# A change to a kernel

A Trainium2 kernel in raw Bass. Each change is traced through the code before it is run; then its result is given, and at the end why.

## The inputs

From the reference program:

~~~python
D_MODEL = 1024
BATCH = 1
SEQ = 512
DEPTH = 2
DEC_BATCH = 8
DEC_SEQ = 8
PAST_LEN = 2048
PAGE_SIZE = 128
N_MIXERS = 2
N_ATTN_LAYERS = (DEPTH + N_MIXERS - 1) // N_MIXERS
N_REC_LAYERS = DEPTH // N_MIXERS
N_HEADS = 16
QK_NOPE = 64
QK_ROPE = 32
V_HEAD = 64
Q_LORA = 512
KV_LORA = 256
ROPE_THETA = 10000.0
SOFTMAX_SCALE = (QK_NOPE + QK_ROPE) ** -0.5
Q_BLOCK = 128
LRU_WIDTH = D_MODEL
N_LRU_BLOCKS = 8
LRU_BLOCK = LRU_WIDTH // N_LRU_BLOCKS
LRU_C = 8.0
REC_CONV_W = 4
D_FF = 3 * D_MODEL
FFN_CONV_W = 3
EPS = 1e-6
kernel_name = "hybrid_mla_rglru_convffn_step"
~~~

The reference program's inputs, by name, type and shape:

~~~text
x_prompt: float32 [1, 512, 1024]
x_sample: float32 [8, 8, 1024]
cache_ckv: float32 [1, 160, 128, 256]
cache_krope: float32 [1, 160, 128, 32]
page_table: int32 [8, 16]
state_lru_h: float32 [1, 8, 1024]
state_lru_conv: float32 [1, 8, 3, 1024]
state_ffn_conv: float32 [2, 8, 2, 3072]
norm_mix: float32 [2, 1024]
norm_ffn: float32 [2, 1024]
attn_w_down: float32 [1, 1024, 800]
attn_g_q_lora: float32 [1, 512]
attn_w_uq: float32 [1, 512, 1536]
attn_g_kv_lora: float32 [1, 256]
attn_g_qn: float32 [1, 64]
attn_g_qr: float32 [1, 32]
attn_g_kn: float32 [1, 64]
attn_g_kr: float32 [1, 32]
attn_w_uk: float32 [1, 256, 16, 64]
attn_w_uv: float32 [1, 256, 16, 64]
attn_w_o: float32 [1, 1024, 1024]
rec_w_in: float32 [1, 1024, 2048]
rec_conv_w: float32 [1, 4, 1024]
rec_conv_b: float32 [1, 1024]
rec_w_a: float32 [1, 8, 128, 128]
rec_b_a: float32 [1, 8, 128]
rec_w_i: float32 [1, 8, 128, 128]
rec_b_i: float32 [1, 8, 128]
rec_lambda: float32 [1, 1024]
rec_w_out: float32 [1, 1024, 1024]
ffn_w_up: float32 [2, 1024, 6144]
ffn_conv_w: float32 [2, 3, 3072]
ffn_conv_b: float32 [2, 3072]
ffn_w_down: float32 [2, 3072, 1024]
~~~

## The kernel

This version passes the check below. Parts that the changes do not touch are left out, as marked.

~~~python
from contextlib import ExitStack
import concourse.bass as bass
from concourse import mybir
F32 = mybir.dt.float32
F32R = mybir.dt.float32r
I32 = mybir.dt.int32
BF16 = mybir.dt.bfloat16
ALU = mybir.AluOpType
ACT = mybir.ActivationFunctionType
AX = mybir.AxisListType
P = 128
D = 1024
DC = D // P
TP, NB, TS = 512, 8, 8
TN = NB * TS
T = TP + TN
HT = T // 2
NH, DN, DR, DV = 16, 64, 32, 64
# ... lines 19 to 25 left out
RW, FW = 4, 3
# ... lines 27 to 37 left out
UQ_CHUNK = [0, 8, 1, 2, 9, 3, 10, 4, 5, 11, 6, 7]
# ... lines 39 to 47 left out
RING, LEAD = 4, 2
R0, R1, XN, AP_ = 0, 9216, 17280, 26496
ARENA = 35136
A_UK, A_CKV, A_OT, A_V, A_QC, A_P = 0, 5120, 8576, 13184, XN, AP_
# ... lines 52 to 56 left out
def build(nc, I, O):
    with ExitStack() as ctx:
# ... lines 59 to 64 left out
        raw = sb("raw", [P, RING, 1024])
        wlo = nc.alloc_sbuf_tensor_at("wlo", [P, RING, 1024], F32R, offset=raw_at)
        whi = sb("whi", [P, RING, 1024], F32R)
# ... lines 68 to 70 left out
        arena = sb("arena", [P, ARENA])
# ... lines 72 to 96 left out
        def f32(v):
            return v.bitcast(F32)
# ... lines 99 to 114 left out
        xn_hi = area(XN, DC, T, dt=F32R)
        xn_lo = area(XN + DC * T, DC, T, dt=F32R)
# ... lines 117 to 119 left out
        w_hi, w_lo, w_lh, w_used = sem("w_hi"), sem("w_lo"), sem("w_lh"), sem("w_used")
        acc_free = [sem(f"acc_free{i}") for i in range(2)]
        block = ctx.enter_context(nc.Block())
        def load_tile(sp, t, src, it=0):
            if t >= RING:
                sp.wait_ge(w_used, t - RING + 1 + 4 * it)
            if t == UK0 + 1 + RING:
                sp.wait_ge(w_lo, UK0 + 2)
            sp.dma_start(raw[:, t % RING, :].rearrange("p (k n) -> p k n", n=P), src).then_inc(w_loaded[t % 4], 16)
        def split_hi(act, t, it=0):
            act.wait_ge(w_loaded[t % RING], loaded(t) + 16 * it)
            if t >= RING:
                act.wait_ge(w_used, t - RING + 1 + 4 * it)
            act.copy(whi[:, t % RING, :], raw[:, t % RING, :]).then_inc(w_hi, 1)
        def split_hi_half(act, t, h):
            if h == 0:
                act.wait_ge(w_loaded[t % RING], loaded(t))
                act.wait_ge(w_used, t - RING + 1)
            c = slice(512 * h, 512 * h + 512)
            ins = act.copy(whi[:, t % RING, c], raw[:, t % RING, c])
            if h:
                ins.then_inc(w_hi, 1)
        def split_lo_half(pool, t, h):
            if h == 0:
                pool.wait_ge(w_hi, t + 1)
            c = slice(512 * h, 512 * h + 512)
            ins = pool.tensor_tensor(wlo[:, t % RING, c], raw[:, t % RING, c], f32(whi[:, t % RING, c]), ALU.subtract)
            ins.then_inc(w_lo if h else w_lh, 1)
        def split_lo(pool, t, it=0):
# ... lines 149 to 154 stand in the diff
                pe.matmul(o, wh, b, start=False, stop=False, skip_group_check=resumed)
            for o, a in zip(out, xh):
                mm = pe.matmul(o, wl, a, start=False, stop=last, skip_group_check=resumed)
            return mm
        def halves(v):
            return [v[:, 0:HT], v[:, HT:T]]
        def acc(p):
            return [ps[:, 2 * p, 0:HT], ps[:, 2 * p + 1, 0:HT]]
        def tile_product(pe, t, a, xh, xl, it=0, at=0, kn=8, ready=None, part=None):
            if t:
                pe.wait_ge(w_lo, t + 1 + 4 * it)
            if a >= 2:
                pe.wait_ge(acc_free[a % 2], a // 2 + 2 * it)
            wh = whi[:, t % RING, :].rearrange("p (k n) -> p k n", n=P)
            wl = wlo[:, t % RING, :].rearrange("p (k n) -> p k n", n=P)
            both = ready or kn < 8 or part
            for h in (slice(0, 2),) if both else (slice(0, 1), slice(1, 2)):
                for k in part or range(kn):
                    if ready:
                        ready(k)
                    mm = product(pe, acc(a % 2)[h], wh[:, at + k, :], wl[:, at + k, :],
                                 halves(xh[:, k, :])[h], halves(xl[:, k, :])[h], k == 0, k == kn - 1)
            return mm
        def low_last_product(pe, t, a, xh, xl, ready=None, part=range(8), out=None, low=None):
            pe.wait_ge(w_hi, t + 1)
            if out is None:
                pe.wait_ge(acc_free[a % 2], a // 2)
            wh = whi[:, t % RING, :].rearrange("p (k n) -> p k n", n=P)
            wl = wlo[:, t % RING, :].rearrange("p (k n) -> p k n", n=P)
            out = out or acc(a % 2)
            turns = (slice(0, 2),) if ready else (slice(0, 1), slice(1, 2))
            for g in turns:
                for k in part:
                    if ready:
                        ready(k)
                    for o, h, l in zip(out[g], halves(xh[:, k, :])[g], halves(xl[:, k, :])[g]):
                        pe.matmul(o, wh[:, k, :], h, start=k == 0, stop=False)
                        pe.matmul(o, wh[:, k, :], l, start=False, stop=False)
            low = part if low is None else low
            if low:
                pe.wait_ge(w_lo, t + 1)
            for g in turns:
                for k in low:
                    for o, h in zip(out[g], halves(xh[:, k, :])[g]):
                        mm = pe.matmul(o, wl[:, k, :], h, start=False, stop=k == 7)
# ... lines 200 to 204 left out
        class Chain:
            def __init__(self, eng, s, base=0):
                self.eng, self.s, self.n = eng, s, base
            def __call__(self, ins):
                ins.then_inc(self.s, 1)
# ... lines 210 to 214 left out
        n_ln = sem("n_ln")
        n_rs = sem("n_rs")
        n_hi = sem("n_hi")
        n_lo = sem("n_lo")
# ... lines 219 to 221 left out
        def norm_high(act, i, c):
            act.activation(xn_hi[:, c, :], xT[:, c, :], ACT.Copy, scale=gain(i, c)).then_inc(n_hi, 1)
# ... lines 224 to 228 left out
        def norm_chunk_dve(dve, i, c):
            dve.wait_ge(n_hi, DC * i + c + 1)
            dve.scalar_tensor_tensor(out=xn_lo[:, c, :], in0=xT[:, c, :], scalar=gain(i, c),
                                     in1=f32(xn_hi[:, c, :]), op0=ALU.mult, op1=ALU.subtract).then_inc(n_lo, 1)
# ... lines 233 to 249 left out
        def norm_ready(pe, i):
            return lambda k: pe.wait_ge(n_lo, DC * i + k + 1)
        def add_x(dve, t, d, bank=None):
            dve.wait_ge(w_used, t + 1)
# ... lines 254 to 315 left out
        def input_sums(pe):
            pe.wait_ge(xt_ev, 3)
            for i in range(XTOK):
                n = P if i < 4 else TN
                pe.wait_ge(x_dg1, i + 1)
                mm = pe.matmul(ps[:, 6 + i // 4, (i % 4) * P:(i % 4) * P + n], ones[0:n, :], diag[0:n, i, 0:n],
                               start=True, stop=True)
            mm.then_inc(n_ss, 1)
# ... lines 324 to 331 left out
        def input_root(act):
            act.wait_ge(n_ss, 1)
            act.activation(rs[0][:, 0:TP], ps[:, 6, :], ACT.Ln, bias=EPS, scale=1.0 / D)
            act.activation(rs[0][:, TP:T], ps[:, 7, 0:TN], ACT.Ln, bias=EPS, scale=1.0 / D).then_inc(n_ln, 1)
            act.wait_ge(n_ln, 1)
# ... lines 337 to 372 left out
        d_f, d_hi, d_lo, d_ch = sem("d_f"), sem("d_hi"), sem("d_lo"), sem("d_ch")
# ... lines 374 to 387 left out
                pe.wait_ge(d_ln, 1)
            n = P if c < 6 else DR
            ones_product(pe, bank, ones[0:n, 0:n], src[0:n, :], n=n).then_inc(d_ss, 1)
        def down_add(pool, c):
            pool.wait_ge(d_sq, c + 1)
            if c in (2, 3):
# ... lines 394 to 415 stand in the diff
            pe.wait_ge(s_cst, 16)
            ones_product(pe, 6, rotm[0:DR, 0:DR], krw[0:DR, 1, :], n=DR).then_inc(kr_rot, 1)
        def rows_out(pe, a, blocks):
            pe.wait_ge(d_f, 6)
            pe.wait_ge(kr_ok, 1)
            pe.wait_ge(acc_free[a % 2], a // 2)
# ... lines 422 to 431 left out
        def down_act(act):
            for t in range(7):
                split_hi(act, t + LEAD)
# ... lines 435 to 455 left out
        def down_low(dve, c):
            dve.wait_ge(d_hi, c + 1)
            hi, lo = (cq_hi[:, c, :], cq_lo[:, c, :]) if c < 4 else (ckv_hi[:, c - 4, :], ckv_lo[:, c - 4, :])
            dve.tensor_tensor(lo, down_dst(c), f32(hi), ALU.subtract).then_inc(d_lo, 1)
        def down_evacuate(dve, t):
            dve.wait_ge(w_used, t + 1)
# ... lines 462 to 523 left out
        def load_uq(sp, t):
            sp.wait_ge(w_used, t - RING + 1)
# ... lines 526 to 535 left out
        def load_latent(sp, t, name, k):
            sp.wait_ge(w_used, t - RING + 1)
            if t - RING in (UK0, UK0 + 1):
                sp.wait_ge(w_lo, t - RING + 1)
            sp.dma_start(raw[:, t % RING, :], I[name][0, k * P:(k + 1) * P].rearrange("p h d -> p (h d)"))\
              .then_inc(w_loaded[t % RING], 16)
        def uk_high(act, k):
            t = UK0 + k
            act.wait_ge(w_loaded[t % RING], loaded(t))
            act.copy(uk[:, 0, k, 0:768], raw[:, t % RING, 0:768])
            act.copy(uk[:, 0, k, 896:1152], raw[:, t % RING, 768:1024]).then_inc(w_hi, 1)
        def uk_low(pool, k):
            t = UK0 + k
            pool.wait_ge(w_hi, t + 1)
            pool.tensor_tensor(uk[:, 1, k, 0:768], raw[:, t % RING, 0:768], f32(uk[:, 0, k, 0:768]), ALU.subtract)
            pool.tensor_tensor(uk[:, 1, k, 896:1152], raw[:, t % RING, 768:1024], f32(uk[:, 0, k, 896:1152]),
                               ALU.subtract).then_inc(w_lo, 1)
        def uk_turn(pe, k, a):
            t = UK0 + k
            pe.wait_ge(w_loaded[t % RING], loaded(t))
# ... lines 556 to 559 left out
            mm.then_inc(w_used, 1)
        def uk_turned(act, k, a):
            act.wait_ge(w_used, UK0 + k + 1)
# ... lines 563 to 583 left out
        def uq_pe(pe):
            for p in range(12):
                mm = tile_product(pe, UQ_TILE[p], UQ_ACC[p], cq_hi, cq_lo, at=4 * (p % 2), kn=4,
                                  ready=(lambda k: pe.wait_ge(d_lo, k + 1)) if p == 0 else None)
                mm.then_inc(w_used if p % 2 else u_half, 1)
# ... lines 589 to 638 left out
        def uq_evacuate(dve, p):
            a = UQ_ACC[p]
            if p % 2:
                dve.wait_ge(w_used, UQ_TILE[p] + 1)
# ... lines 643 to 648 left out
        def uq_finish(dve, p):
# ... lines 650 to 652 left out
            if c < 8:
                for k in range(2):
                    r = slice(DN * k, DN * k + DN)
                    ins = dve.scalar_tensor_tensor(out=qc[0:DN, 2 * c + k, :], in0=qraw[r, p % 2, :],
                                                   scalar=smallg[r, G_QNS:G_QNS + 1], in1=rs[p % 2][r, :],
                                                   op0=ALU.mult, op1=ALU.mult)
                ins.then_inc(u_f, 1)
# ... lines 660 to 674 left out
        def uq_place(eng, q):
            r = ROPES.index(q)
            eng.wait_ge(u_ch, 3 * r + 2)
            for k in range(4):
                part = slice(DR * k, DR * k + DR)
                ins = eng.tensor_tensor(qc[DN:DN + DR, 4 * (UQ_CHUNK[q] - 8) + k, :], qt[0][part, :], qt[1][part, :], ALU.add)
            ins.then_inc(u_ch, 1)
# ... lines 682 to 711 left out
        def value_block(pe, i):
            if i == 0:
                pe.wait_ge(w_lo, UV0 + 2)
# ... lines 715 to 745 left out
        def values_pe(pe):
# ... lines 747 to 757 left out
            pe.transpose(ps[0:n, 0, 0:P], ckv[:, 0, TP:T], ident).then_inc(w_used, 2)
            pe.transpose(ps[0:n, 0, P:2 * P], ckv[:, 1, TP:T], ident)
            pe.transpose(ps[0:n, 0, KL:KL + DR], krw_rope[:, TP:T], ident[0:DR, 0:DR]).then_inc(on_ps, 1)
# ... lines 761 to 768 left out
        def values_dve(dve):
            key_evacuate(dve, 0)
            uq_done(dve, 11)
            for odd in range(2):
                pick = lambda v: v.rearrange("p (h o) t -> p h o t", o=2)[:, :, odd, :]
                ins = dve.tensor_scalar(pick(qs[DN * odd:DN * odd + DN, :, :]), pick(qc[0:DN, :, TP:T]),
                                        smallg[0:DN, G_KN:G_KN + 1], None, ALU.mult)
            ins.then_inc(qs_ok, 1)
            value_kept(dve, dve.tensor_copy, 2, v_dve)
            value_kept(dve, dve.tensor_copy, 3, v_dve)
            for k in range(4):
                ins = dve.tensor_copy(kcat[DN:DN + DR, k, :], krw_rope[:, :])
            ins.then_inc(k_rope, 1)
# ... lines 782 to 791 left out
            for j in range(4):
                dve.wait_ge(qa_hi, j + 1)
                dve.tensor_tensor(head_turn(qabs[1], j), ps[:, QA_BANK[j], :].rearrange("p (h b t) -> p b h t", h=8, b=NB),
                                  f32(head_turn(qabs[0], j)), ALU.subtract).then_inc(qa_lo, 1)
# ... lines 796 to 820 left out
        def key_pair(pe, j):
            if j >= 1:
                pe.wait_ge(k_ln, j)
            else:
                pe.wait_ge(w_lo, UK0 + 2)
# ... lines 826 to 844 left out
        def key_norm(dve, j):
# ... lines 846 to 848 left out
            for k in range(2):
                r = slice(DN * k, DN * k + DN)
                ins = dve.scalar_tensor_tensor(out=kcat[0:DN, (2 * j + k) % 4, :], in0=kflat[j][r, :],
                                               scalar=smallg[r, G_KN:G_KN + 1], in1=rs[0][r, :],
                                               op0=ALU.mult, op1=ALU.mult)
            ins.then_inc(k_cat, 1)
# ... lines 855 to 864 left out
        def new_scores(pe, h):
            if h == 8:
                pe.wait_ge(p_nev, 1)
            pe.matmul(ps[0:TN, 7, (h % 8) * TN:(h % 8 + 1) * TN], kcat[0:96, h % 4, TP:T], qc[0:96, h, TP:T],
# ... lines 869 to 877 left out
        def attend(pe, heads):
# ... lines 879 to 881 left out
            for kb in range(4):
                for h in heads:
                    r = slice(DV * (h % 2), DV * (h % 2) + DV)
                    mm = pe.matmul(ps[r, 6, kb * P:TP], vals[:, kb, h * DV:(h + 1) * DV], pT[h % 4][:, kb, kb * P:TP],
# ... lines 886 to 937 left out
        def prompt_dve(dve):
            for u in range(UNITS + 1):
# ... lines 940 to 949 left out
                    m = (v % 4 + 1) * P
                    dve.wait_ge(p_exp, v + 1)
                    dve.reciprocal(cols[:, 8 + v % 4:9 + v % 4], cols[:, 4 + v % 4:5 + v % 4]).then_inc(p_inv, 1)
                    dve.wait_ge(p_inv, v + 1)
                    dve.tensor_scalar(pr[v % 4][:, 0:m], pr[v % 4][:, 0:m], cols[:, 8 + v % 4:9 + v % 4], None,
                                      ALU.mult).then_inc(p_ok, 1)
# ... lines 956 to 962 stand in the diff
                    if u in (32, UNITS - 1):
                        new_block(dve, 0 if u == 32 else 1)
                    if u == 32:
                        dve.memset(cpg[:, 0:PAGES, KL:KL + 1], 1.0).then_inc(s_init, 1)
            lo_dve(dve, 0, 0, 0)
            query_low(dve, 0, 0, True)
            outputs(dve, 7)
        def outputs(dve, j):
# ... lines 971 to 973 left out
            dve.tensor_copy(oT[:, j, 0:TP], ps[:, 6, :]).then_inc(p_oev, 1)
        def new_block(dve, g):
            dve.wait_ge(p_n, 8 * g + 8)
            for b in range(NB):
                ins = dve.tensor_tensor(snew[0:TN, b, g * 64:(g + 1) * 64].rearrange("p (h t) -> p h t", h=8),
                                        ps[0:TN, 7, :].rearrange("p (h b t) -> p b h t", h=8, b=NB)[:, b],
                                        nmask[:, b * TS:(b + 1) * TS].unsqueeze(1).to_broadcast([TN, 8, TS]), ALU.add)
            ins.then_inc(p_nev, 1)
# ... lines 982 to 1014 left out
        def page_load(sp, b, par, i, free):
# ... lines 1016 to 1019 left out
            elif (free and i >= 4) or i >= 8 or (par and not free):
# ... lines 1021 to 1126 left out
        def query_low(dve, b, par, first):
# ... lines 1128 to 1134 left out
            dve.tensor_tensor(qr_s[DR:2 * DR, par, :], snew[DN:DN + DR, bass.ds(b, 1), :].rearrange("p a q -> p (a q)"),
                              f32(qr_s[2 * DR:3 * DR, par, :]), ALU.subtract).then_inc(q_lo, 1)
# ... lines 1137 to 1180 left out
        def lo_dve(dve, b, par, i):
# ... lines 1182 to 1187 left out
            dve.tensor_tensor(ct_all(ct_lo, i), ps[:, 4 - i % 2, 0:n], f32(ct_all(ct_hi, i)), ALU.subtract).then_inc(t_lo, 1)
# ... lines 1189 to 1200 left out
        def group_pool(pool, b, g):
# ... lines 1202 to 1208 left out
            pool.tensor_tensor(dst, a_sb[g % 2].rearrange("p a (h t) -> p (a h) t", t=TS),
                               ssq[:, g % 2, :].unsqueeze(2).to_broadcast([P, 4 * NH, TS]), ALU.mult).then_inc(g_s1, 1)
        LO_PAGES = [3, 4, 6, 7, 14, 15]
        def sample_pool(pool):
            rope_pool(pool, 0, 0)
            for n in range(PAGES * NB):
# ... lines 1215 to 1224 left out
                if n // PAGES == LAST and n % PAGES in LO_PAGES:
# ... lines 1226 to 1228 left out
                    pool.wait_ge(w_lo, WO0 + m // 2 + 1) if m % 2 else pool.wait_ge(w_lh, m // 2 + 4)
# ... lines 1230 to 1245 left out
        def tail_dve(dve, b, par, i):
# ... lines 1247 to 1257 left out
            if 6 <= i <= 9:
# ... lines 1259 to 1261 left out
                dve.tensor_tensor(v, v, mb.unsqueeze(1).to_broadcast([P, len(PARTS[i - 6]), HQ]),
                                  ALU.subtract).then_inc(x_sub, 1)
# ... lines 1264 to 1268 left out
            if i == 15:
                dve.wait_ge(x_ct, b + 1)
                for k in range(2):
                    ins = dve.tensor_copy(ctxT[:, k, :, bass.ds(b * TS, TS)],
                                          ps[:, 7, k * P:(k + 1) * P].rearrange("p (h t) -> p h t", t=TS))
                ins.then_inc(x_cev, 1)
# ... lines 1275 to 1336 left out
        def wo_first(pe, d, ks):
            if ks[0] == 0:
                pe.wait_ge(w_lo, WO0 + d + 1)
# ... lines 1340 to 1345 left out
            wh, wl = wo_tile(d)
# ... lines 1347 to 1349 left out
        def wo_second(pe, d):
            if d >= 2:
                pe.wait_ge(acc_free[(WO0 + d) % 2], (WO0 + d + AOFF) // 2)
            wh, wl = wo_tile(d)
# ... lines 1354 to 1359 left out
        def wo_both(pe, d):
            pe.wait_ge(w_lo, WO0 + d + 1)
            pe.wait_ge(acc_free[(WO0 + d) % 2], (WO0 + d + AOFF) // 2)
            wh, wl = wo_tile(d)
# ... lines 1364 to 1370 left out
        def prompt_low(pool, c):
            pool.wait_ge(o_pl, 2 * c + 1)
            pool.tensor_tensor(o1_lo[:, c, 0:HT], oT[:, c, 0:HT], f32(o1_hi[:, c, :]), ALU.subtract).then_inc(o_pl, 1)
        def wo_add(dve, d):
            t = WO0 + d
            dve.wait_ge(w_used, t + 1)
# ... lines 1377 to 1402 left out
        def sample_dve(dve):
# ... lines 1404 to 1417 left out
            dve.tensor_copy(oT[:, :, TP:T], ps[:, 6, :].rearrange("p (c t) -> p c t", c=DC)).then_inc(o_ev, 1)
            for c in range(DC):
                dve.wait_ge(d_hi, c + 7)
                dve.tensor_tensor(o2_lo[:, c, :], oT[:, c, HT:T], f32(o2_hi[:, c, :]), ALU.subtract).then_inc(d_lo, 1)
# ... lines 1422 to 1461 left out
        def attention_out_pe(pe):
            for d in range(DC):
                (wo_second if d < 4 else wo_both)(pe, d).then_inc(w_used, 1)
        def rec_out_pe(pe):
# ... lines 1466 to 1473 left out
            low_last_product(pe, OUT0, OUT0 + AOFF, h_hi, h_lo, part=last, ready=chunk_ready).then_inc(w_used, 1)
            low_last_product(pe, OUT0 + 1, OUT0 + 1 + AOFF, h_hi, h_lo, part=last).then_inc(w_used, 1)
            low_last_product(pe, OUT0 + 2, OUT0 + 2 + AOFF, h_hi, h_lo, part=last, out=third, low=range(DC)).then_inc(w_used, 1)
            states_pe(pe)
            for d in range(3, DC):
                low_last_product(pe, OUT0 + d, OUT0 + d + AOFF, h_hi, h_lo).then_inc(w_used, 1)
# ... lines 1480 to 1490 left out
        S = {k: sem(f"f_{k}") for k in ("nat", "par", "parev", "conv", "silu", "h", "ch", "tail", "tailev", "store")}
# ... lines 1492 to 1534 left out
        def pair_sum(dve, l, t0, s, p, i):
# ... lines 1536 to 1539 left out
            if i == 0:
                dve.wait_ge(w_loaded[t % RING], loaded(t) + 16 * it)
                dve.wait_ge(w_loaded[(t + 1) % RING], loaded(t + 1) + 16 * it)
                dve.tensor_tensor(s_raw[b][:, 0, :], a21, a22, ALU.add).then_inc(f_sum, 1)
            elif i == 1:
                dve.tensor_tensor(a21, a11, a21, ALU.subtract).then_inc(f_sum, 1)
            elif i == 2:
                dve.wait_ge(f_sum, SUM0 + 4 * n + 1)
                dve.tensor_tensor(s_raw[b][:, 1, :], s_raw[b][:, 0, :], a11, ALU.subtract).then_inc(f_sum, 1)
            else:
                dve.wait_ge(f_sum, SUM0 + 4 * n + 3)
                dve.tensor_tensor(s_raw[b][:, 2, :], a12, s_raw[b][:, 1, :], ALU.subtract).then_inc(f_sum, 1)
# ... lines 1552 to 1574 left out
        def pair_low(pool, l, t0, s, p):
# ... lines 1576 to 1581 left out
            def sum_low(i):
                pool.tensor_tensor(s_lo_op[b][:, i, :], s_raw[b][:, i, :], f32(s_hi(b, i)), ALU.subtract).then_inc(f_lo, 1)
            def half_low(half, u, s_):
                pool.tensor_tensor(half(wlo, u), half(raw, u), f32(half(whi, u)), ALU.subtract).then_inc(s_, 1)
            def second_low(u):
                pool.wait_ge(w_hi, u + 1 + 4 * it)
                half_low(second_half, u, w_lo)
            pool.wait_ge(f_sum, SUM0 + 4 * n + 3)
            pool.wait_ge(w_hi, t + 1 + 4 * it)
# ... lines 1591 to 1599 left out
            pool.wait_ge(w_hi, t + 2 + 4 * it)
# ... lines 1601 to 1604 left out
        def pair_product(pe, bank, wh, wl, op, ks, first, last, resumed=True, low=None):
            wh, wl = wh.rearrange("p (k n) -> p k n", n=P), wl.rearrange("p (k n) -> p k n", n=P)
# ... lines 1607 to 1620 left out
        def eight_pe(pe, l, t0, s, p):
            t, it, n = pair_of(l, t0, s, p)
            every = range(HK)
            for i in range(2):
                u, x, y = t + i, 2 - 2 * i, 3 - 2 * i
                left, right = [first_half(v, u) for v in (whi, wlo)], [second_half(v, u) for v in (whi, wlo)]
                pe.wait_ge(w_hi, u + 1 + 4 * it)
                pe.wait_ge(acc_free[1 - i], (u + AOFF) // 2 + 2 * it)
                pair_product(pe, x, *left, B11, every, True, True, False, (w_lo, u + 1 + 4 * it)).then_inc(f_ps, 1)
# ... lines 1630 to 1632 left out
                pair_product(pe, x, *right, B22, every, False, True).then_inc(w_used, 1)
        def eight_add(dve, l, t0, s, p, norm):
            t, it, n = pair_of(l, t0, s, p)
            for i in range(2):
# ... lines 1637 to 1640 left out
                dve.wait_ge(w_used, t + i + 1 + 4 * it)
# ... lines 1642 to 1644 left out
        def pair_pe(pe, l, t0, s, p, between=None):
# ... lines 1646 to 1664 left out
            pe.wait_ge(w_hi, t + 1 + 4 * it)
# ... lines 1666 to 1681 left out
            if p == 0:
# ... lines 1683 to 1685 left out
                pair_product(pe, y, *a12, B21, late, False, True, False).then_inc(w_used, 1)
# ... lines 1687 to 1695 left out
            pe.wait_ge(w_hi, t + 2 + 4 * it)
# ... lines 1697 to 1702 left out
            if p:
                if b == 0:
                    pe.wait_ge(*acc_0)
                pair_product(pe, y, *a12, B21, every, True, True, False, a12_low).then_inc(w_used, 1)
            added(3 if apart(l, s, p) else 5 if b == 0 else 4)
            pair_product(pe, x, *a22, T4, every, False, True, True, a22_low).then_inc(w_used, 1)
        def add(dve, p, i, j, bank, sem_=None):
            v = xT[:, 2 * p + i, j * HT:(j + 1) * HT]
            ins = dve.tensor_tensor(v, v, ps[:, bank, 0:HT], ALU.add)
            if sem_:
                ins.then_inc(sem_, 1)
# ... lines 1714 to 1719 left out
        def pair_add(dve, l, t0, s, p, norm):
# ... lines 1721 to 1742 left out
            def right():
                dve.wait_ge(w_used, t + 1 + 4 * it)
# ... lines 1745 to 1769 left out
            dve.wait_ge(w_used, t + 2 + 4 * it)
# ... lines 1771 to 1804 left out
        def ffn_pe(pe, l, t0, i):
            def up(s, r, first):
                for j in range(2):
                    t = t0 + 2 * j
                    it = s * 6 + r
                    tile_product(pe, t, t + AOFF, xn_hi, xn_lo, it,
                                 ready=norm_ready(pe, i) if first and j == 0 else None).then_inc(w_used, 1)
# ... lines 1812 to 1818 left out
                    tile_product(pe, t + 1, t + AOFF + 1, xn_hi, xn_lo, it).then_inc(w_used, 1)
# ... lines 1820 to 1924 left out
        def ffn_dve(dve, l, t0, nxt):
# ... lines 1926 to 1931 left out
            def up(s, r):
                R = (l * THIRDS + s) * 4 + r
                for j in range(2):
# ... lines 1935 to 1943 left out
                    dve.wait_ge(w_used, t + 1 + 4 * it)
# ... lines 1945 to 1953 left out
                    dve.wait_ge(w_used, t + 2 + 4 * it)
# ... lines 1955 to 1969 left out
            def first_operands(R, r):
                hi, rw, lo = t_hi_op[:, r, :, :], t_raw[r], t_lo_op[r]
                dve.tensor_tensor(rw[:, T1, :], hf[:, 0, HT:T], hf[:, 0, 0:HT], ALU.subtract).then_inc(f_raw, 1)
# ... lines 1973 to 1975 left out
                dve.tensor_tensor(lo[:, T1, :], rw[:, T1, :], f32(hi[:, T1, :]), ALU.subtract).then_inc(S["h"], 1)
            def second_operands(s, R, r):
                hi, rw, lo = t_hi_op[:, r, :, :], t_raw[r], t_lo_op[r]
                dve.tensor_tensor(rw[:, T3, :], hf[:, 1, HT:T], hf[:, 0, HT:T], ALU.subtract).then_inc(f_raw, 1)
# ... lines 1980 to 1982 left out
                dve.tensor_tensor(rw[:, T4, :], hf[:, 1, 0:HT], rw[:, T2, :], ALU.subtract).then_inc(f_raw, 1)
# ... lines 1984 to 1986 left out
                dve.tensor_tensor(lo[:, B21:B22 + 1, :], hf[:, 1, :].rearrange("p (a n) -> p a n", a=2),
                                  f32(hi[:, B21:B22 + 1, :]), ALU.subtract).then_inc(S["h"], 1)
                dve.wait_ge(f_cast, 4 * R + 4)
                dve.tensor_tensor(lo[:, T3:T4 + 1, :], rw[:, T3:T4 + 1, :], f32(hi[:, T3:T4 + 1, :]),
                                  ALU.subtract).then_inc(S["h"], 1)
# ... lines 1992 to 2030 left out
        XP = RW - 1
        XW = TP + XP
        XS = XP + TS
        XB = XW + NB * XS
        XC = XB - XP
        xrb = area(R1, 2, XB)
# ... lines 2037 to 2044 left out
        mm_ = [rs[2], area(A_P + 5120, T)]
        HL = (1 + NB) * (1 + XP)
        hl = area(A_P, DC, HL)
# ... lines 2048 to 2053 left out
        r_c1, r_sc, r_q = sem("r_c1"), sem("r_sc"), sem("r_q")
        r_conv, r_hi, r_lo, r_ga, r_gi, r_ta, r_ti, r_a, r_m, r_y, r_ge, r_yh, r_yl = (
            sem("r_conv"), sem("r_hi"), sem("r_lo"), sem("r_ga"), sem("r_gi"), sem("r_ta"), sem("r_ti"),
            sem("r_a"), sem("r_m"), sem("r_y"), sem("r_ge"), sem("r_yh"),
            sem("r_yl"))
# ... lines 2059 to 2082 left out
        def xr_t(n):
            return REC0 + (2 * n - 1 if n else 0)
        def gb_t(n):
            return REC0 + (2 * n + 2 if n < DC - 1 else 2 * n + 1)
# ... lines 2087 to 2099 left out
        def rec_gates(pe, n):
# ... lines 2101 to 2104 left out
            for g, (bank, free) in enumerate(gates):
                if n >= 1:
                    pe.wait_ge(free, n)
                for i, h in enumerate(halves(xch[:, n % 2, :])):
# ... lines 2109 to 2111 left out
            for g, (bank, free) in enumerate(gates):
                for i, l in enumerate(halves(xcl[:, n % 2, :])):
                    mm = pe.matmul(ps[:, bank + i, 0:HT], gw[:, g, 0, n, :], l, start=False, stop=True)
                mm.then_inc((r_ga, r_gi)[g], 1)
        def rec_pe(pe):
            for n in range(DC + 1):
                if n < DC:
                    t = xr_t(n)
                    low_last_product(pe, t, t + AOFF, xn_hi, xn_lo, ready=norm_ready(pe, 2) if n == 0 else None)\
                        .then_inc(w_used, 1)
# ... lines 2122 to 2124 left out
                if n == 1:
                    pe.wait_ge(n_ln, 3)
                if n > 1:
                    rec_gates(pe, n - 1)
                t = gb_t(n - 1)
                low_last_product(pe, t, t + AOFF, xn_hi, xn_lo).then_inc(w_used, 1)
# ... lines 2131 to 2134 left out
        def rec_gates_act(act, n):
# ... lines 2136 to 2140 left out
            if n >= 2:
                act.wait_ge(r_sc, n - 1)
# ... lines 2143 to 2151 left out
            act.activation(mm_[n % 2], aa[n % 2], ACT.Square).then_inc(r_a, 1)
# ... lines 2153 to 2155 left out
        def rec_cast(act, n):
            act.wait_ge(r_conv, n + 1)
            src, dst = prompt_new(xcv[:, n % 2, :], 0), xch[:, n % 2, :]
            act.copy(dst[:, 0:TP], src[0])
            act.copy(dst[:, TP:T].rearrange("p (b t) -> p b t", t=TS), src[1]).then_inc(r_hi, 1)
        def rec_act(act):
            for n in range(DC + 3):
                if n < DC:
                    split_hi(act, xr_t(n) + LEAD)
# ... lines 2165 to 2169 left out
                if n % 2 and n >= 3:
                    for m in rec_pair(n - 3):
                        t = gb_t(m)
# ... lines 2173 to 2177 left out
                if n == DC + 1:
                    split_hi(act, OUT0 + LEAD)
                if 1 <= n <= DC:
                    split_hi(act, gb_t(n - 1) + LEAD)
                if n < DC:
                    t = xr_t(n)
                    act.wait_ge(acc_free[t % 2], (t + AOFF) // 2 + 1)
                    if n >= 2:
                        act.wait_ge(r_lo, n - 1)
# ... lines 2187 to 2192 stand in the diff
                    rec_gates_act(act, n - 1)
                if n < DC - 1:
                    rec_cast(act, n)
                if n % 2 == 0 and 2 <= n <= DC:
                    for m in rec_pair(n - 2):
                        act.wait_ge(r_m, m + 1)
                        act.activation(mm_[m % 2], mm_[m % 2], ACT.Sqrt, scale=-1.0).then_inc(r_q, 1)
        def rec_new(v):
            return v[:, TP:T].rearrange("p (b t) -> p b t", t=TS)
        def rec_conv(dve, n, ch):
            t = xr_t(n)
            buf, out = xrb[:, n % 2, :], xcv[:, n % 2, 0:XC]
            if n >= 2:
                dve.wait_ge(r_conv, n - 1)
            ch(dve.tensor_copy(buf[:, XW:XB].rearrange("p (b t) -> p b t", t=XS)[:, :, 0:XP],
                               rpar[:, n, R_CS:R_CS + NB * XP].rearrange("p (b w) -> p b w", b=NB)))
# ... lines 2209 to 2217 stand in the diff
                                               scalar=rpar[:, n, R_CW + k:R_CW + k + 1], in1=out,
                                               op0=ALU.mult, op1=ALU.add)
                if k < RW - 1:
                    ch(ins)
            ins.then_inc(r_conv, 1)
        def rec_input(dve, n):
# ... lines 2224 to 2226 left out
            dve.scalar_tensor_tensor(out=v[:, 0:TP], in0=v[:, 0:TP], scalar=1.0, in1=xp_, op0=ALU.add, op1=ALU.mult)
            dve.scalar_tensor_tensor(out=rec_new(v), in0=rec_new(v), scalar=1.0, in1=xs_, op0=ALU.add, op1=ALU.mult)
            dve.wait_ge(r_a, 2 * n + 2)
            dve.scalar_tensor_tensor(out=mm_[n % 2], in0=mm_[n % 2], scalar=1.0, in1=th, op0=ALU.add,
                                     op1=ALU.mult).then_inc(r_m, 1)
        def rec_scan(dve, n, ch):
            a, v, m = aa[n % 2], ri[n % 2], mm_[n % 2]
            dve.wait_ge(r_q, n + 1)
            ch(dve.scalar_tensor_tensor(out=v, in0=v, scalar=0.5, in1=m, op0=ALU.mult, op1=ALU.mult))
            a0, b0 = rec_new(a)[:, :, 0:1], rec_new(v)[:, :, 0:1]
            h0 = rpar[:, n, R_H:R_H + NB].unsqueeze(2)
            ch(dve.tensor_tensor(cols[:, 16:24].unsqueeze(2), a0, h0, ALU.mult))
# ... lines 2239 to 2244 stand in the diff
        def rec_branch(dve, n):
            t = gb_t(n)
            dve.wait_ge(w_used, t + 1)
            dve.tensor_tensor(two(gl[:, n % 2, :]), pair(t % 2), two(rs[0]), ALU.mult).then_inc(acc_free[t % 2], 1)
        def rec_join(dve, n):
            dve.wait_ge(r_ge, n + 1)
            if n >= 2:
                dve.wait_ge(r_yl, n - 1)
            dve.tensor_tensor(yh[:, n % 2, :], mm_[n % 2], gl[:, n % 2, :], ALU.mult).then_inc(r_y, 1)
        def rec_low(eng, n):
            eng.wait_ge(r_yh, n + 1)
            eng.tensor_tensor(h_lo[:, n, :], yh[:, n % 2, :], f32(h_hi[:, n, :]), ALU.subtract).then_inc(r_yl, 1)
        def rec_dve(dve, ch):
            ch(dve.memset(xrb[:, :, 0:XP], 0.0))
            dve.wait_ge(n_rs, 3)
            for n in range(DC + 2):
# ... lines 2261 to 2263 left out
                    rec_conv(dve, n, ch)
                if n % 2 and n >= 3:
                    for m in rec_pair(n - 3):
                        rec_scan(dve, m, ch)
                if n < DC - 1:
# ... lines 2269 to 2274 stand in the diff
                    for m in range(DC - 4, DC - 2):
# ... lines 2276 to 2288 stand in the diff
                    pool.wait_ge(r_m, DC)
                if n < DC:
                    pool.wait_ge(r_hi, n + 1)
                    src, hi, lo = prompt_new(xcv[:, n % 2, :], 0), f32(xch[:, n % 2, :]), xcl[:, n % 2, :]
# ... lines 2293 to 2299 stand in the diff
        def gw_pool(pool):
            for g in range(2):
                pool.wait_ge(res_h, g + 1)
                pool.tensor_tensor(gw[:, g, 1, :, :].rearrange("p a b -> p (a b)"), gw_raw[:, g, :],
                                   f32(gw[:, g, 0, :, :]).rearrange("p a b -> p (a b)"), ALU.subtract)\
                    .then_inc(res_l, 1)
        def states_pe(pe):
            for c in range(DC):
                mm = pe.transpose(ps[0:HL, 6 + c // 4, (c % 4) * P:(c % 4 + 1) * P], hl[:, c, :], ident)
            mm.then_inc(rp_ps, 1)
        def states_dve(dve):
            dve.wait_ge(rp_ps, 2)
            dve.tensor_copy(hn[0:HL, :].rearrange("p (a b) -> p a b", a=2), ps[0:HL, 6:8, :]).then_inc(rp_ev, 1)
        def rec_store(sp):
# ... lines 2314 to 2316 left out
            sp.dma_start(O["lru_conv_prompt"][0, 0], hn[1 + NB:1 + NB + XP, :]).then_inc(s_onat, 16)
            for w in range(XP):
                row = 1 + NB + XP + w * NB
# ... lines 2320 to 2432 left out
        def _(pool):
            pool.wait_ge(w_hi, 1)
            for c in range(0, 1024, 256):
                pool.tensor_tensor(wlo[:, 0, c:c + 256], raw[:, 0, c:c + 256], f32(whi[:, 0, c:c + 256]), ALU.subtract)\
                    .then_inc(w_lh if c < 768 else w_lo, 1)
            for t in range(1, UK0):
                split_lo(pool, t)
                if t - LEAD in (1, 2, 3, 5):
                    down_add(pool, t - LEAD)
            for k in range(2):
                uk_low(pool, k)
            for t in range(UQ_TILE[11], WO0):
                split_lo(pool, t)
            pool.wait_ge(w_lo, WO0)
# ... lines 2447 to 2449 left out
            split_lo(pool, WO0 + 3)
            for d in range(DC):
                if d >= 4 - LEAD:
                    split_lo(pool, WO0 + d + LEAD)
# ... lines 2454 to 2457 left out
            ffn_pool(pool, 1, FFN1, None)
        @block.scalar
        def _(act):
            for i in (1, 3):
                load_x(act, i)
            act.preload_act_table_set("natural_log_exp_and_others")
# ... lines 2464 to 2475 stand in the diff
            uq_act(act)
            values_act(act)
            prompt_act(act)
            sample_act(act)
            proj_act(act, WO0, 1, WO0 + 3)
            ffn_act(act, 0, FFN0, 1, 2)
            rec_act(act)
            proj_act(act, OUT0, 3, OUT0 + LEAD)
# ... lines 2484 to 2521 left out
_OUTS = [("y_prompt", (1, TP, D)), ("y_sample", (NB, TS, D)), ("ckv_prompt", (1, 1, TP, KL)),
         ("krope_prompt", (1, 1, TP, DR)), ("ckv_sample", (1, NB, TS, KL)), ("krope_sample", (1, NB, TS, DR)),
# ... lines 2524 to 2526 left out
def constants():
# ... lines 2528 to 2540 left out
    ok = (j[:, None] // TS == j[None, :] // TS) & (j[:, None] <= j[None, :])
    c[:TN, C_NM:C_NM + TN] = np.where(ok, 0.0, NEG)
    pos = np.concatenate([np.arange(TP), PAGES * PAGE + np.arange(TN) % TS]).astype(np.float32)
# ... lines 2544 to 2554 left out
    arrays, I, O = {}, {}, {}
# ... lines 2556 to 2558 left out
        I[name] = nc.dram_tensor(f"in_{name}", a.shape, _mybir.dt.from_np(a.dtype), kind="ExternalInput").ap()
# ... lines 2560 to 2564 left out
~~~

## The check

Each version is built for the chip and then run in the instruction-level simulator with its race detector on. The run must end, and the outputs must be finite and agree with the reference within bounds. A version can fail by a data race, a semaphore race, a deadlock, NaN or inf, wrong values, a read of memory that it has not written, or a refusal by the build. The simulator fills memory that was never written with NaN and refuses most reads of bytes that still belong to an earlier tile.

## Change 1, to the kernel above

~~~diff
--- before.py
+++ after.py
@@ -149,6 +149,11 @@
             pool.wait_ge(w_hi, t + 1 + 4 * it)
             pool.tensor_tensor(wlo[:, t % RING, :], raw[:, t % RING, :], f32(whi[:, t % RING, :]),
                                ALU.subtract).then_inc(w_lo, 1)
+        def split_lo_twice(pool, t):
+            pool.wait_ge(w_hi, t + 1)
+            for c in (slice(0, 512), slice(512, 1024)):
+                ins = pool.tensor_tensor(wlo[:, t % RING, c], raw[:, t % RING, c], f32(whi[:, t % RING, c]), ALU.subtract)
+            ins.then_inc(w_lo, 1)
         def product(pe, out, wh, wl, xh, xl, first, last, resumed=False):
             for o, a, b in zip(out, xh, xl):
                 pe.matmul(o, wh, a, start=first, stop=False, skip_group_check=resumed)
@@ -394,22 +399,40 @@
                 pool.wait_ge(d_ac, c - 1)
             acc_ = rs[1] if c < 4 else rs[2]
             pool.tensor_tensor(acc_, acc_, d_square[c], ALU.add).then_inc(d_ac, 1)
+        def first_tiles(pe):
+            wh = [whi[:, t, :].rearrange("p (k n) -> p k n", n=P) for t in range(2)]
+            wl = [wlo[:, t, :].rearrange("p (k n) -> p k n", n=P) for t in range(2)]
+            pe.wait_ge(w_hi, 2)
+            for k in range(DC):
+                pe.wait_ge(n_hi, k + 1)
+                for t in range(2):
+                    for o, h in zip(acc(t), halves(xn_hi[:, k, :])):
+                        pe.matmul(o, wh[t][:, k, :], h, start=k == 0, stop=False)
+                if k == 3:
+                    input_sums(pe)
+            for t in range(2):
+                for k in range(DC):
+                    if t == 0 and k % 2 == 0 and k < 6:
+                        pe.wait_ge(w_lh, k // 2 + 1)
+                    elif t == 1 or k == 6:
+                        pe.wait_ge(w_lo, t + 1)
+                    for o, h in zip(acc(t), halves(xn_hi[:, k, :])):
+                        pe.matmul(o, wl[t][:, k, :], h, start=False, stop=False)
+            for t in range(2):
+                for k in range(DC):
+                    pe.wait_ge(n_lo, k + 1)
+                    for o, l in zip(acc(t), halves(xn_lo[:, k, :])):
+                        mm = pe.matmul(o, wh[t][:, k, :], l, start=False, stop=k == DC - 1)
+                mm.then_inc(w_used, 1)
         def down_pe(pe):
             pe.wait_ge(rp_ev, 1)
             pe.wait_ge(xt_ev, XTOK)
-            for t in range(7):
-                tile_product(pe, t, t, xn_hi, xn_lo, ready=first_ready(pe) if t == 0 else None).then_inc(w_used, 1)
-                if t == 0:
-                    input_sums(pe)
-                if t == 1:
-                    pe.wait_ge(n_ln, 1)
+            first_tiles(pe)
+            pe.wait_ge(n_ln, 1)
+            for t in range(2, 7):
+                tile_product(pe, t, t, xn_hi, xn_lo).then_inc(w_used, 1)
                 if t in (4, 6):
                     down_sum(pe, t - 1)
-        def first_ready(pe):
-            def ready(k):
-                pe.wait_ge(w_lh, k // 2 + 1) if k < 6 else pe.wait_ge(w_lo, 1)
-                pe.wait_ge(n_lo, k + 1)
-            return ready
         def key_rotate(pe):
             pe.wait_ge(kr_n, 1)
             pe.wait_ge(d_ln, 3)
@@ -956,7 +979,7 @@
                 if u < UNITS:
                     if u % 8 == 1 and h // 2 < 7:
                         key_evacuate(dve, h // 2 + 1)
-                    if u % 8 == 4 and h // 2 < 7:
+                    if (u == 5 or u % 8 == 4 and u > 4) and h // 2 < 7:
                         key_norm(dve, h // 2 + 1)
                     if u % 8 == 7 and u >= 15:
                         outputs(dve, u // 8 - 1)
@@ -2187,6 +2210,9 @@
                         act.wait_ge(r_m, n - 1)
                     act.activation(xcv[:, n % 2, 0:XC], xrb[:, n % 2, 0:XC], ACT.Identity,
                                    bias=rpar[:, n, R_CB:R_CB + 1], scale=rpar[:, n, R_CW:R_CW + 1]).then_inc(r_c1, 1)
+                    act.copy(hl[:, n, 1 + NB:1 + NB + XP], xrb[:, n % 2, TP:XW])
+                    act.copy(hl[:, n, 1 + NB + XP:HL].rearrange("p (w b) -> p b w", b=NB),
+                             xrb[:, n % 2, XW:XB].rearrange("p (b t) -> p b t", t=XS)[:, :, TS:XS])
                 if n == DC - 1:
                     rec_cast(act, n)
                 if 1 <= n <= DC:
@@ -2209,9 +2235,6 @@
             dve.wait_ge(w_used, t + 1)
             gate_out(dve, t % 2, buf, XP, XS).then_inc(acc_free[t % 2], 1)
             dve.wait_ge(acc_free[t % 2], (t + AOFF) // 2 + 1)
-            dve.tensor_copy(hl[:, n, 1 + NB:1 + NB + XP], buf[:, TP:XW])
-            dve.tensor_copy(hl[:, n, 1 + NB + XP:HL].rearrange("p (w b) -> p b w", b=NB),
-                            buf[:, XW:XB].rearrange("p (b t) -> p b t", t=XS)[:, :, TS:XS])
             dve.wait_ge(r_c1, n + 1)
             for k in range(1, RW):
                 ins = dve.scalar_tensor_tensor(out=out, in0=buf[:, k:k + XC],
@@ -2239,6 +2262,8 @@
             ch(dve.tensor_tensor(b0, b0, cols[:, 16:24].unsqueeze(2), ALU.add))
             ch(dve.memset(a0, 0.0))
             dve.tensor_tensor_scan(m, a, v, 0.0, ALU.mult, ALU.add).then_inc(r_sc, 1)
+        def rec_states(dve, n):
+            m = mm_[n % 2]
             dve.wait_ge(r_sc, n + 1)
             dve.tensor_copy(hl[:, n, 0:1], m[:, TP - 1:TP])
             dve.tensor_copy(hl[:, n, 1:1 + NB].unsqueeze(2), rec_new(m)[:, :, TS - 1:TS])
@@ -2269,6 +2294,8 @@
                     rec_conv(dve, n, ch)
                 if n % 2 and n >= 3:
                     for m in rec_pair(n - 3):
+                        if n <= DC:
+                            rec_states(dve, m)
                         rec_join(dve, m)
                 if n == DC:
                     dve.wait_ge(r_yl, DC - 4)
@@ -2276,13 +2303,15 @@
                         rec_low(dve, m)
                 if 1 <= n <= DC:
                     rec_input(dve, n - 1)
+            for m in range(DC - 2, DC):
+                rec_states(dve, m)
             dve.wait_ge(r_yl, DC - 2)
             for m in range(DC - 2, DC):
                 rec_low(dve, m)
         def rec_pool(pool):
             for n in range(DC + 1):
                 if n < DC:
-                    split_lo(pool, xr_t(n) + LEAD)
+                    split_lo_twice(pool, xr_t(n) + LEAD)
                 if n == 0:
                     gw_pool(pool)
                 if n == DC:
@@ -2293,7 +2322,7 @@
                     pool.tensor_tensor(lo[:, 0:TP], src[0], hi[:, 0:TP], ALU.subtract)
                     pool.tensor_tensor(rec_new(lo), src[1], rec_new(hi), ALU.subtract).then_inc(r_lo, 1)
                 if 1 <= n <= DC:
-                    split_lo(pool, gb_t(n - 1) + LEAD)
+                    split_lo_twice(pool, gb_t(n - 1) + LEAD)
                 if n % 2 == 0 and 4 <= n < DC:
                     for m in rec_pair(n - 4):
                         rec_low(pool, m)
@@ -2464,12 +2493,11 @@
             load_rows(act)
             input_squares(act)
             split_hi(act, 0)
+            split_hi(act, 1)
             act.wait_ge(rp_ev, 1)
             act.wait_ge(xt_ev, XTOK)
             for c in range(DC):
                 norm_high(act, 0, c)
-                if c == 4:
-                    split_hi(act, 1)
             input_root(act)
             down_act(act)
             decay_act(act)
~~~

### Trace

1. Hunks in order.
- `split_lo_twice`: pool split in two 512-column halves, one `w_lo` increment.
- `first_tiles`: tiles 0 and 1 interleaved on PE, PSUM banks 0-3, waits on `w_hi`, `n_hi`, `w_lh`, `w_lo`, `n_lo`, increments `w_used`. `input_sums` (banks 6, 7) now runs inside it; `first_ready` is removed.
- `key_norm(1)` moves from u=4 to u=5 on DVE.
- `rec_act`: two ACT copies from `xrb` into `hl`; the same copies leave `rec_conv` on DVE.
- `rec_scan` loses its tail, `dve.wait_ge(r_sc, n + 1)` and two `hl` copies; these become `rec_states`.
- `rec_dve` calls `rec_states` before each `rec_join` when `n <= DC`, and for m=6, 7 after the loop.
- `rec_pool` uses `split_lo_twice`.
- ACT does `split_hi(act, 1)` before `norm_high` rather than at c=4.

2. `split_lo_twice`. `wlo` sits at `offset=raw_at`, apparently on top of `raw`, so the subtract is in place. Does halving let the second half read something the first wrote? Columns 0:512 and 512:1024 are disjoint. One increment follows the second op. Each Pool core takes instructions in FIFO order, so each core finished its first half before its second. `uk_low` is built the same way, and the `w_hi` wait has the same value with `it=0`.

3. `first_tiles`, waits. `pe.wait_ge(w_hi, 2)` needs both ACT splits, which now precede `norm_high` and need only raw tiles 0 and 1; `load_tile` waits on nothing for t<4. At k=0 the wait is `n_hi`≥1, at k=7 `n_hi`≥8, all from `norm_high`. Low parts for t=0: k=0, 2, 4 wait `w_lh` 1, 2, 3. The pool writes 256 columns per step, which is two k blocks, so each wait covers k and k+1. k=6 waits `w_lo`≥1, the fourth quarter. t=1 waits `w_lo`≥2 from `split_lo(pool, 1)`. The xn_lo pass waits `n_lo` k+1. Every operand has its producer.

4. `first_tiles`, PSUM. `acc(0)` is banks 0, 1 and `acc(1)` banks 2, 3, and `start=k == 0` occurs once per bank. `input_sums` uses 6 and 7, so its `start=True` cannot clear the open groups: the Trainium skill's PSUM page limits a clear to the bank written. `rp_ev` and `xt_ev` are waited for first, as before. Can `input_sums` at k=3 hang on `x_dg1`? Its producer is left out; the printed `norm_high` and `norm_chunk_dve` chain waits for no `n_ss`, so no cycle shows. `w_used` goes 1 then 2 at tile ends, so reloads of slots 0 and 1 follow all reads. Tile 2 still waits `acc_free[0]`≥1 and comes after `n_ln`.

5. `key_norm`. At u=4 and u=5 the head is presumably 1 (four units per head), so j=1 both times, writing `kcat` slots 2 and 3, needed first by head 2 at u=8. DVE at u=5 is still before that. u=12, 20 and so on are unchanged. The lines computing h and the PE schedule are left out; nothing printed makes a cycle.

6. ACT copies into `hl`. Is `xrb` complete? They follow `act.wait_ge(acc_free[t % 2], (t + AOFF) // 2 + 1)`, which DVE's `gate_out` raises. TP:XW is its last three prompt columns; TS:XS (8..10) of each batch lies past the three-column prefix. Out and in views are both [P, 8, 3]. Is the buffer overwritten at n+2? `r_c1` is raised before the copies, so that increment does not cover them. But DVE's `rec_conv(n+1)` waits `r_c1`≥n+2, raised by an ACT activation behind the copies in a strict FIFO, and `rec_conv(n+2)` comes later on DVE. For `states_pe`, the casts that raise `r_yh` come later on ACT, then `rec_low`, then `r_yl`. Columns from 1+NB up do not meet those of `rec_states`.

7. `rec_states` placement. `rec_pair` is left out; the calls imply (0,1) at n=3, (4,5) at n=7, (6,7) at n=9. For n=3, 5, 7 `rec_states(m)` runs before `rec_join(m)`, so any `r_y` guard on overwriting `mm_` also covers the state reads. For 6 and 7 it runs after the joins but before the final `rec_low` calls, so `r_yl` covers `hl`. The output bytes are all written in time.

8. What went with the removed block? The wait `dve.wait_ge(r_sc, n + 1)` stood at the end of `rec_scan` and served two readers of `m`: the `hl` copies and the later `rec_join`, which computes `yh` from `mm_[n % 2]`. At n=3: scan(0), scan(1), then `rec_states(0)` waits `r_sc`≥1 before join(0), and `rec_states(1)` waits ≥2 before join(1). Covered. At n=9, `if n <= DC` is 9<=8, false. The DVE order is scan(6), scan(7), join(6), join(7), then `rec_states(6)`.

9. Is join(6) covered otherwise? scan(7) holds several `ch(...)` steps on the same queue after scan(6); assuming `Chain` waits for its own increments (its body is partly left out), scan(6) has finished. join(7) reads `mm_[1]`, written by scan(7)'s last instruction, `dve.tensor_tensor_scan(m, a, v, ...).then_inc(r_sc, 1)`, which no printed DVE instruction now waits for. Its own waits are `r_ge`≥8 and `r_yl`≥6. `r_yl` 6 comes from the `rec_low` calls of n=8, before scan(7).

10. Can `r_ge`≥8 imply scan(7)? It would if ACT's activation for m=7 came behind something waiting on join(6). The ACT lines are left out. However, ACT's loop runs to n=DC+2=10, past the n=9 trip that handles `rec_pair(6)` in the odd branch, which suggests the `r_y` casts for 6 and 7 fall at n=10. ACT's printed `r_sc` wait is `n - 1`, at most 6. No printed line links `r_ge` 8 to `r_sc` 8.

11. Does queue order suffice on VectorE? The vector page says its DRAIN does not make a same-engine read-after-write safe and that a semaphore is wanted; it also says one intervening op removed the stale read on silicon, and join(6) does intervene. Yet `pair_sum` waits `f_sum` for an op two back, with another between, so this kernel orders such a pair by semaphore. A race detector counts the ordering, not the latency.

12. Weighing. PE, Pool, ACT and key changes close on printed waits. The one open access is join(7) reading `mm_[1]` at n=9 with the `r_sc` wait moved behind it. The forecast is a data race there, on every schedule unless left-out ACT lines order it.

Verdict before the run: it fails with a data race (chance of passing: 30 in 100).

### Result

The version failed with a data race.

~~~text
RaceCondition: Single-core race (core 0)
READ(arena) without proper synchronization with prior op WRITE(arena) which is DVE instruction #1473, but this READ is only synchronized with DVE instructions through #1472.
Prior Instruction I-10889 : DVE TensorScalarPtr wait:S[d_ch]>=76 out=[dt.float32@arena_set+31616:[[35136, 128], [1, 576]]] in=[dt.float32@arena_set+26784:[[35136, 128], [1, 576]], 0, dt.float32@arena_set+15664:[[35136, 128], [1, 576]]] op0=AluOpType.mult reverse0=False op1=AluOpType.add reverse1=False apply_transpose=False is_tensor_scalar_addr=False is_scalar_tensor_tensor=True is_tensor_tensor_scan=True negate_second_output=False  update:S[r_sc]++1
Current Instruction I-10895 : DVE TensorTensor wait:S[r_yl]>=6 out=[dt.float32@arena_set+33216:[[35136, 128], [1, 576]]] in=[dt.float32@arena_set+31616:[[35136, 128], [1, 576]], dt.float32@arena_set+15088:[[35136, 128], [1, 576]]] op=AluOpType.mult  update:S[r_y]++1
~~~

## Trying a fix

Steps 8 and 9 found it: offset 31616 is `mm_[1]`, `A_P + 5120`. The prior write raises `r_sc` in `rec_scan(7)`; the read, waiting for `r_yl` 6, is `rec_join(7)`. Giving the join its own `r_sc` wait covers it wherever `rec_states` stands.

~~~diff
--- before.py
+++ after.py
@@ -2273,4 +2273,5 @@
             dve.tensor_tensor(two(gl[:, n % 2, :]), pair(t % 2), two(rs[0]), ALU.mult).then_inc(acc_free[t % 2], 1)
         def rec_join(dve, n):
+            dve.wait_ge(r_sc, n + 1)
             dve.wait_ge(r_ge, n + 1)
             if n >= 2:
~~~

`rec_join(7)` now waits for `r_sc` 8, raised by the write reported. Those scans already precede the join on DVE, so no deadlock follows. At join 6 the uncounted eighth increment is ordered after the seventh by the `d_ch` waits in scan 7, as in earlier pairs. The late `rec_states` calls still precede the last `rec_low` calls. The remaining risk is a later fault in the output projection or state store, where left-out lines decide. Chance of passing: 88 in 100.

The patched version passed the check.

The run confirms that an `r_sc` wait ahead of the read in `rec_join` closes the reported race and that nothing later fails the check; the patched version was not run on a chip. The patch cures the fault and keeps every line of the change. For m below 6, `rec_states` has already made the same wait. Placing the wait in an else branch of `if n <= DC` would also serve. No run tested any hunk alone.

## Why change 1 failed

The deciding rule comes from the message, and the Trainium skill's VectorE page agrees: program order does not make a same-engine read-after-write safe. Before the change the wait stood in `rec_scan`, right after each scan and so ahead of both joins. The page also measured that one intervening DVE op removes the stale read, and join(6) intervenes, so a chip would likely return right values here; that is not run.

The trace in hindsight. Steps 8 to 10 decided it: the wait removed with the block, and the n=9 trip where `rec_states` follows the joins. One clause of step 9 is too wide: `rec_states(7)` does wait for `r_sc`>=8, but after join(7), so it comes too late. Step 9 assumed how `Chain` waits; the printed `wait:S[d_ch]>=76` on the scan supports it. Step 10 left the ACT lines open, and the message settles that `r_ge` does not order scan(7) before join(7). Steps 4, 5 and 7 also rested on left-out lines (`x_dg1`, the prompt schedule, `rec_pair`); the patched version keeps those edits, so the check raises nothing against them.

To carry over. When a block carrying a semaphore wait moves later on the same VectorE queue, list every later reader that used that wait, and trace the last loop trip, where a guard such as `if n <= DC` skips the moved block.
